# A change to a kernel

A Trainium2 kernel in raw Bass. Each change is traced through the code before it is run; then its result is given, and at the end why.

## The inputs

From the reference program:

~~~python
D_MODEL = 1024
BATCH = 1
SEQ = 256
DEPTH = 2
N_MEM = 256
D_FF = 2816
EPS = 1e-6
GLA_HEADS = 4
GLA_DK = D_MODEL // 2 // GLA_HEADS
GLA_DV = D_MODEL // GLA_HEADS
GLA_GATE_RANK = 16
GLA_GATE_TAU = 16.0
GLA_CHUNK = 64
MLA_HEADS = 8
MLA_Q_RANK = 384
MLA_KV_RANK = 256
MLA_NOPE = 128
MLA_ROPE = 64
MLA_DV = 128
ROPE_BASE = 10000.0
Q_BLOCK = 128
MEM_HEADS = 4
MEM_DH = 128
MEM_Q_WIDTH = MEM_HEADS * MEM_DH
MIX_WIDTH = D_MODEL + MEM_Q_WIDTH
GLA_WIDTHS = (GLA_HEADS * GLA_DK, GLA_HEADS * GLA_DK, GLA_HEADS * GLA_DV,
              GLA_GATE_RANK, GLA_HEADS * GLA_DV, MEM_Q_WIDTH)
GLA_IN = sum(GLA_WIDTHS)
GLA_SPLITS = tuple(int(c) for c in np.cumsum(GLA_WIDTHS)[:-1])
MLA_WIDTHS = (MLA_Q_RANK, MLA_KV_RANK, MLA_ROPE, MEM_Q_WIDTH)
MLA_IN = sum(MLA_WIDTHS)
MLA_SPLITS = tuple(int(c) for c in np.cumsum(MLA_WIDTHS)[:-1])
N_GLA = (DEPTH + 1) // 2
N_MLA = DEPTH // 2
DEPTH_2 = 1
D_MIX = D_MODEL
D_LRU = D_MIX // 2
LRU_HEADS = 8
CONV_WIDTH = 4
LRU_C = 8.0
def setup_inputs(seed=0):
    out = dict(first_inputs(seed))
    for name, value in second_inputs(seed + 1).items():
        if name != "x":
            out[name + "_2"] = value
    return out
def setup_inputs(seed=0):
    import zlib
    import numpy as np
    out = dict(_drawn_inputs(seed))
    spreads = {}
    factors = {'ffn1_norm': 3.083,
     'ffn2_norm': 3.936,
     'mem_norm': 7.709,
     'memq_norm': 8.0,
     'memk_norm': 8.0,
     'gla_out_norm': 4.093,
     'mla_q_norm': 8.0,
     'mla_kv_norm': 8.0,
     'mla_qn_norm': 8.0,
     'mla_qr_norm': 8.0,
     'mla_kn_norm': 8.0,
     'mla_kr_norm': 8.0,
     'norm1_g_2': 4.01,
     'conv_b_2': 3.542,
     'lru_ba_f_2': 29.041,
     'lru_bx_f_2': 27.014,
     'lru_ba_b_2': 33.028,
     'lru_bx_b_2': 21.443,
     'norm2_g_2': 4.974,
     'normf_g_2': 22.856}
    for name, (base, spread) in spreads.items():
        noise = np.random.default_rng([zlib.crc32(name.encode()), seed]).standard_normal(out[name].shape)
        drawn = base * np.exp(spread * noise) if base else spread * noise
        out[name] = __import__('jax').numpy.asarray(drawn.astype(out[name].dtype))
    for name, factor in factors.items():
        out[name] = (out[name] * factor).astype(out[name].dtype)
    return out
~~~

## The kernel

This version passes the check below. Parts that the changes do not touch are left out, as marked.

~~~python
from contextlib import ExitStack
import concourse.bass as bass
from concourse import mybir
import numpy as np
ALU = mybir.AluOpType
ACT = mybir.ActivationFunctionType
AX = mybir.AxisListType
F32 = mybir.dt.float32
F32R = mybir.dt.float32r
BF16 = mybir.dt.bfloat16
I32 = mybir.dt.int32
P = 128
D = 1024
KD = D // P
T = 256
TT = T // P
# ... lines 17 to 19 left out
CW = 256
NCH = FF // CW
N_EVEN, N_ODD = (NCH + 1) // 2, NCH // 2
NFFN = 4
# ... lines 24 to 28 left out
MEMW = EH * EDH
CAT = (D + MEMW) // P
DL = 512
CT = DL // P
CONV = 4
LRU_C = 8.0
NE, CAP, FE = 16, 32, 2048
WIDES = 11
RING = 9
WARM = 3
NJ = P // CAP
SLOT = 2048
# ... lines 41 to 46 stand in the diff
    for name, n in names:
        VROW[name] = at
        at += n
    return at
NVA = _pack([("ffn1", 16), ("ffn2", 16), ("mix", 16), ("mem", 16), ("norm1", 8), ("norm2", 8), ("gla_b", 4),
# ... lines 52 to 58 stand in the diff
    c = np.zeros((P, NCONST), np.float32)
    i = np.arange(P)
    c[:, C_ID:C_ID + P] = np.eye(P)
    c[:, C_ONES:C_ONES + P] = 1.0
    c[:, C_BLK:C_BLK + P] = (i[:, None] // ROPE) == (i[None, :] // ROPE)
# ... lines 64 to 94 left out
def program(nc, A, out):
    ctx = ExitStack()
    with ctx:
        def sem(name):
            return ctx.enter_context(nc.semaphore(name))
# ... lines 100 to 104 left out
        keep, keep_at = place("keep", 52736 - 10 * SLOT - ARENA)
# ... lines 106 to 114 left out
        xT = words(KD * T).rearrange("p (k t) -> p k t", k=KD)
        xn = words(TT * D).rearrange("p (t d) -> p t d", t=TT)
# ... lines 117 to 120 left out
        memhat = words(KD * T).rearrange("p (k t) -> p k t", k=KD)
        memT = words(KD * T).rearrange("p (k t) -> p k t", k=KD)
        cst = words(NCONST)
        ident, ones = cst[:, C_ID:C_ID + P], cst[:, C_ONES:C_ONES + P]
# ... lines 125 to 130 stand in the diff
        small = words(256)
        rrow = words(T)
        x = xnT.rearrange("p k t -> p (k t)").rearrange("p (t d) -> p t d", t=TT)
        sq = xn.rearrange("p t d -> p (t d)")
        xs = sq.rearrange("p (k t) -> p k t", k=KD)
        up_sb = sq[:, 2 * T:4 * T].rearrange("p (j t) -> p j t", j=2)
        rcol = small[:, 28:30]
# ... lines 138 to 153 left out
        ps = ctx.enter_context(nc.psum_tensor("ps", [P, 8, HALF], F32))
        def bank(b):
            return ps[:, b, :]
        ybank = ps[:, 4:8, :].rearrange("p (t h) n -> p t h n", t=TT)
        def yT(k):
            return ps[:, 4 + k // 2, (k % 2) * T:(k % 2 + 1) * T]
# ... lines 160 to 203 left out
        x_ready = sem("x_ready")
# ... lines 205 to 209 left out
        wout_used = sem("wout_used")
        tile_done = sem("tile_done")
        act_out = sem("act_out")
        dve_out = sem("dve_out")
# ... lines 214 to 218 left out
        y_bank = sem("y_bank")
        nsq_done = sem("nsq_done")
# ... lines 221 to 223 left out
        r_done = sem("r_done")
# ... lines 225 to 271 left out
        four_low = sem("four_low")
        odd_zero = sem("odd_zero")
        four_fold = sem("four_fold")
        lru_full = sem("lru_full")
# ... lines 276 to 282 stand in the diff
        r_exp = sem("r_exp")
        r_aff = sem("r_aff")
        onehot_ready = sem("onehot_ready")
        gx_done = sem("gx_done")
        gx_half = sem("gx_half")
        xe_half = sem("xe_half")
        moe_ready = [sem(f"moe_ready{i}") for i in range(WIDES)]
        moe_used = sem("moe_used")
        xe_ready = sem("xe_ready")
# ... lines 292 to 308 left out
        def plan(name, bnk, eng):
            count[eng] += 1
            where[name] = (len(order), bnk, eng, count[eng])
            order.append(name)
        def done(name):
            return where[name][0] + 1
        def out_of(name):
            _, _, eng, n = where[name]
            return (act_out if eng == "act" else dve_out), n
        def tbank(name):
            return bank(where[name][1])
# ... lines 320 to 428 left out
            plan(f"lg{i}", 4 + i, "dve")
        for i in range(CT):
            plan(f"fa{i}", i, "dve")
        for i in range(CT):
# ... lines 433 to 444 stand in the diff
        for name in order:
            b = where[name][1]
            prev[name] = seen.get(b)
# ... lines 448 to 464 left out
        def mix_slot_free(eng, n):
# ... lines 466 to 468 left out
            if what.startswith("wout"):
                i = (*WOUT, WOUT2)[int(what[-1])].index(i)
                eng.wait_ge(wout_used, (0, CAT // 2, CAT)[("wout0", "wout1", "wout2").index(what)] + i + 1)
# ... lines 472 to 487 left out
            eng.wait_ge(tile_done, done(task))
# ... lines 489 to 538 left out
        def flat(ap):
            return ap.rearrange("p a b -> p (a b)")
# ... lines 541 to 544 left out
        PAR = (0, 0, 1, 1)
# ... lines 546 to 588 left out
        ehid, ehT = [flat(xT)[:, i * HALF:(i + 1) * HALF] for i in (2, 3)]
        esilu = ehid
        eout = flat(xT)[:, 0:2 * HALF].rearrange("p (h n) -> p h n", h=2)
        E0 = 8 * SLOT
        aff = v3(E0, TT, NE)
        slot_rows = v3(E0 + 32, TT, NE + 1)
        S1 = v3(E0 + 72, TT, CAP)
        sge = v3(E0 + 136, TT, P)
        pe_T = v3(E0 + 392, TT, P)
        work = rrow
# ... lines 599 to 605 stand in the diff
        sel, mean_part = cst[:, C_SEL:C_SEL + NE + 1], cst[:, C_PART:C_PART + CAP]
        gain2 = small[:, 240:240 + KD]
        mhalf = small[:, 248:248 + TT]
        mem_rows = slot(8).rearrange("p (t d) -> p t d", t=TT)
# ... lines 610 to 616 left out
        def filled(f, c, b):
            before = sum(N_EVEN if PAR[g] == b else N_ODD for g in range(f))
            return before, c - (b ^ PAR[f])
        def gu_landed(eng, f, c, b):
            before, k = filled(f, c, b)
            eng.wait_ge(gu_ready[b], 32 * (before + 1) - 16 * (b == 0) + k * 16)
        def dn_landed(eng, f, c, b):
            before, k = filled(f, c, b)
            eng.wait_ge(dn_ready[b], 16 * (before + 1) + k * 8)
        @block.sync
        def _(sp):
            def w8(w, c0, n):
                return w.rearrange("(k p) n -> p k n", p=P)[:, :, c0:c0 + n]
            def gu_loads(f, c, b):
# ... lines 631 to 633 left out
                if f % 2 and isinstance(c, int) and c == 1:
                    sp.wait_ge(wout_used, (3, CAT // 2 + 3)[f // 2])
# ... lines 636 to 639 left out
            def dn_load(f, c, b):
                wd = A[f"ffn{f % 2 + 1}_w_down"][f // 2]
                after(sp, dn_used, f, c)
                if f % 2 and isinstance(c, int) and c == 1:
                    sp.wait_ge(wout_used, (CAT // 2, CAT)[f // 2])
# ... lines 645 to 649 left out
            def ffn_loads(f):
                p = PAR[f]
                if f == 0:
                    gu_loads(0, 0, p)
                    sp.dma_start(cst[:, P:NCONST], A["const"][:, P:NCONST]).then_inc(const_loaded, 16)
# ... lines 655 to 743 left out
            for i in range(12):
# ... lines 745 to 760 left out
                if i in (5, 7, 8, 9):
                    sp.wait_ge(wout_used, CAT + (1, None, 2, 3, 4)[i - 5])
# ... lines 763 to 781 left out
            for t in range(TT):
                for h, ready in ((1, out_done), (0, out_act)):
                    sp.wait_ge(ready, t + 1)
                    sp.dma_start(out[0][t * P:(t + 1) * P, h * HALF:(h + 1) * HALF],
                                 xn[:, t, h * HALF:(h + 1) * HALF]).then_inc(stored, 16)
# ... lines 787 to 800 left out
        pieces = []
# ... lines 802 to 837 left out
        E_1 = ("e1", EH, False, D // P, 160, EH)
        M_1 = ("m", MH, True, 0, 96, 2 * EH)
        def stat(at, h, i):
            return small[:, at + 8 * h + i:at + 8 * h + i + 2]
# ... lines 842 to 847 stand in the diff
                if prev[name] is not None:
                    pe.wait_ge(*out_of(prev[name]))
            def end(ins):
                ins.then_inc(tile_done, 1)
            def fed(n, b):
                pe.wait_ge(xnT_dve, 4 * n + b + 1)
            def mean_square(n, to):
                pe.wait_ge(sum_done, n + 1)
                return pe.matmul(to[:, 0:T], mean, sq[:, 0:T], start=True, stop=True)
            def zero_y():
                for b in range(4, 8):
                    pe.matmul(bank(b), zero_bf[0:1, 0:P], zero_bf[0:1, :], start=True, stop=False,
                              skip_group_check=True)
            def ffn(f):
# ... lines 862 to 867 left out
                def gate_up_first(b):
                    if f:
                        pe.wait_ge(gu_split, NCH * f * 2 + 2)
                    for k in range(KD if f else 0):
                        if k % 2 == 0:
                            fed(n, k // 2)
                        for j in range(2):
                            for i in range(2):
                                y = ps[:, 2 * b + j, i * T:(i + 1) * T]
                                for m, (w_, x_) in enumerate(terms(b, i, j, k)):
                                    ins = pe.matmul(y, w_, x_, start=(k == i == m == 0), stop=(k == KD - 1 and m == 2),
                                                    skip_group_check=True)
                    for m, i in () if f else ((0, 0), (1, 0), (0, 1), (1, 1), (2, 0), (2, 1)):
# ... lines 881 to 886 left out
                        for k in range(KD):
# ... lines 888 to 893 left out
                            for j in range(2):
                                w_, x_ = terms(b, i, j, k)[m]
# ... lines 896 to 898 left out
                    if f:
                        mean_square(n, bank(4)).then_inc(rsum_done, 1)
# ... lines 901 to 994 left out
            def piece(name):
                _, sq, _, vals, m, _ = pieces[piece_no[name]]
# ... lines 997 to 1006 left out
            def head_turn(kind, h):
                tag, n, causal_, _, _, before = kind
                begin(f"{tag}.tr{h}")
                pe.wait_ge(pn_done, before + h + 1)
# ... lines 1011 to 1017 left out
            def head_values(kind, values, h):
                tag, n, causal_, _, _, before = kind
                begin(f"{tag}.pv{h}")
                pe.wait_ge(*out_of(f"{tag}.tr{h}"))
                for mt in range(TT):
                    q0 = P if causal_ and mt else 0
                    ins = pe.matmul(tbank(f"{tag}.pv{h}")[:, q0:T], values[:, mt, h * P:(h + 1) * P],
                                    pT[:, h % 2, mt * T + q0:(mt + 1) * T], start=(mt == 0), stop=(mt == 1),
                                    skip_group_check=True)
# ... lines 1027 to 1050 left out
            def project_split(L, first, last):
                for n in range(first, last):
                    s = WOUT[L][n]
                    pe.wait_ge(cat_split, L * CAT // 2 + n + 1)
                    w = weights((f"wout{L}", s), 2)
                    for d in range(KD):
                        for j in range(2):
                            k = 2 * s + j
                            wh, wl = [part[:, j, d * P:(d + 1) * P] for part in w]
                            c_h, c_l = [hi(c)[:, k, :] for c in (catT_hi, catT)]
                            for m, (c_, w_) in enumerate(((c_h, wh), (c_l, wh), (c_h, wl))):
                                ins = pe.matmul(yT(d), w_, c_, start=(n == 0 and d % 2 == j == m == 0),
                                                stop=(n == CAT // 2 - 1 and j == 1 and m == 2), skip_group_check=True)
                        if n == CAT // 2 - 1 and d in (1, 3, 5):
# ... lines 1065 to 1082 stand in the diff
            for _ in range(4):
                pe.matmul(bank(0)[:, 0:P], ident, ident, start=True, stop=True)
            for t in range(TT):
                pe.wait_ge(x_loaded[t], 16)
                for k in range(KD):
                    ins = pe.transpose(yT(k)[:, t * P:(t + 1) * P], xn[:, t, k * P:(k + 1) * P], ident)
# ... lines 1089 to 1304 left out
            for i in range(CT):
                begin(f"fa{i}")
                even_, odd_ = tbank(f"fa{i}")[:, 0:P], tbank(f"fa{i}")[:, P:2 * P]
                pe.matmul(even_, four[:, i, 0:P], fc[:, 0:P], start=True, stop=True, skip_group_check=True)
                pe.matmul(odd_, fodd[:, i, :], fc[:, P:2 * P], start=False, stop=False, skip_group_check=True)
                end(pe.matmul(odd_[0:1, :], four[:, i, P:P + 1], fc[:, 0:P], start=False, stop=True, skip_group_check=True))
            for i in range(CT):
                begin(f"fb{i}")
                pe.wait_ge(*out_of(f"fa{i}"))
                for m in range(2):
                    ins = pe.matmul(tbank(f"fb{i}")[:, 0:T], fab[:, i, m * P:(m + 1) * P], fc[:, 2 * P + m * T:2 * P + (m + 1) * T],
                                    start=(m == 0), stop=(m == 1))
                end(ins)
# ... lines 1318 to 1332 stand in the diff
                return ins
            def rows_back(t, h):
# ... lines 1335 to 1362 stand in the diff
                ins = pe.transpose(tbank("s0")[:, t * P:(t + 1) * P], aff[:, t, 0:1].broadcast_to([P, P]), ident)
            end(ins)
            begin("aft")
# ... lines 1366 to 1373 stand in the diff
            def chosen():
                begin("slt")
                pe.wait_ge(r_work, 1)
                for t in range(TT):
                    ins = pe.transpose(tbank("slt")[:, t * NE:(t + 1) * NE], work[0:NE, t * P:(t + 1) * P],
                                       ident[0:NE, 0:NE])
                end(ins)
            def counted():
                begin("cum")
                pe.wait_ge(tri_ready, 1)
                pe.wait_ge(*out_of("slt"))
                for i, (t, m, of) in enumerate(((0, tri, 0), (1, ones, 0), (1, tri, 1))):
                    ins = pe.matmul(tbank("cum")[:, t * NE:(t + 1) * NE], m, mask[:, of, :], start=(i == 0), stop=(i != 1),
                                    skip_group_check=True)
                end(ins)
            def gather(e, pieces=range(KD), first=False):
# ... lines 1390 to 1400 stand in the diff
            def combine(e, h, tiles=range(TT)):
                pe.wait_ge((eo_act, eo_dve)[h], e + 1)
                for t in tiles:
                    ins = pe.matmul(ybank[:, t, h, :], pe_T[:, t, :], eout[:, h, :], start=False, stop=False,
                                    skip_group_check=True)
                    ins.then_inc(y_done if h == 0 or t == 0 else cmb_done, 1)
            def expert(e, n0, q, first=False, third=False):
                def landed_wide(i):
                    n = n0 + i
                    pe.wait_ge(moe_ready[wide_of(n)], 16 * load_turn(n) + (36 // RING * 16 * q if q is not None else 0))
                    return wide(wide_of(n))
                if first:
                    gather(e)
                if q is not None:
                    pe.wait_ge(xe_ready, e + 1)
                for i in range(8):
                    half = i // 4
                    if i == 0 and q is None:
# ... lines 1419 to 1425 stand in the diff
                    if i == 4 and q is not None:
                        pe.wait_ge(peT_ready, e)
                    w = landed_wide(i).rearrange("p (k n) -> p k n", k=2)
                    for kk in range(2):
                        k = 2 * (i % 4) + kk
                        for j in range(NJ):
                            ins = pe.matmul(ps[j * CAP:(j + 1) * CAP, half, :], xe[:, k, :],
                                            w[:, kk, j * HALF:(j + 1) * HALF], start=(k == 0), stop=(k == KD - 1))
                    ins.then_inc(moe_used, 1)
                    if q is None and i in (1, 2):
                        (chosen, counted)[i - 1]()
                pe.wait_ge(eh_done, e + 1)
                for b in range(4):
                    ins = pe.transpose(bank(0)[:, b * P:(b + 1) * P],
                                       ehid.rearrange("p (q b) -> p b q", b=4)[:, b, :], ident)
                ins.then_inc(tr_done, 1)
                pe.wait_ge(sge_ready, e + 1)
                for t in range(TT):
                    ins = pe.transpose(bank(1)[:, t * P:(t + 1) * P], sge[:, t, :], ident)
                ins.then_inc(tr_done, 1)
                if q is not None:
# ... lines 1447 to 1454 left out
                for i in range(8, 12):
# ... lines 1456 to 1469 left out
                    if third and i < 11:
                        for _ in range(2 if i == 8 else 1):
                            pe.matmul(bank(0), ident, xn[:, 0, 0:HALF], start=True, stop=True)
                if not third:
# ... lines 1474 to 1480 stand in the diff
                    expert(3 * q + 1 + r, 12 + 12 * r, q, first=(r == 0), third=(r == 2))
        @block.scalar
        def _(act):
# ... lines 1484 to 1488 left out
            def feed(n, late=True):
                gname, g0 = GAINS[n]
                for b in range(4):
                    act.wait_ge(x_ready, 4 * n + b + 1)
                    if late:
                        for k in (2 * b, 2 * b + 1):
                            ins = act.activation(hi(xnT)[:, k, :], xT[:, k, :], ACT.Copy, scale=vcol(gname, g0 + k))
                        ins.then_inc(xnT_act, 1)
                    squares(b)
            def squares(b):
                act.activation(sq[:, b * 2 * T:(b + 1) * 2 * T], flat(xT[:, 2 * b:2 * b + 2, :]),
                               ACT.Square).then_inc(nsq_done, 1)
            def root(of):
                act.activation(rrow, of, ACT.Sqrt, bias=epsc).then_inc(r_root, 1)
# ... lines 1503 to 1534 left out
            def ffn(f):
# ... lines 1536 to 1539 left out
                if f == 0:
# ... lines 1541 to 1543 left out
                    for t in range(TT):
                        act.activation(memT[:, 4 * t:4 * t + 4, :], mem_rows[:, t, :], ACT.Square,
                                       accum_out=small[:, 18 + t:19 + t]).then_inc(mem_ssq, 1)
                act.wait_ge(rsum_done, f + 1)
                root(bank(4)[:, 0:T])
                if f == 0:
                    act.wait_ge(mem_ssq, 2)
                    act.activation(small[:, 18:20], small[:, 18:20], ACT.Sqrt, bias=epsc, scale=1.0 / D).then_inc(mem_ssq, 1)
# ... lines 1552 to 1595 left out
            def piece_squares(name):
                i = piece_no[name]
                _, sq, _, vals, _, _ = pieces[i]
# ... lines 1599 to 1604 left out
            def piece_log(name):
                i = piece_no[name]
                _, _, rs, vals, _, inv = pieces[i]
# ... lines 1608 to 1611 left out
            def piece_root(name):
                _, _, rs, vals, _, _ = pieces[piece_no[name]]
# ... lines 1614 to 1626 left out
            def head_exp(kind, i):
                tag, n, causal_, _, at, before = kind
# ... lines 1629 to 1634 left out
            def head_copy(kind, h):
                tag, n, causal_, _, at, before = kind
# ... lines 1637 to 1725 left out
            def gla_squares():
                for t in range(TT):
                    for h in range(GH):
# ... lines 1729 to 1731 left out
                        act.activation(gt1[:, h, :], o_rows[:, t, h * GDV:(h + 1) * GDV], ACT.Square,
                                       accum_out=small[:, 32 + 4 * t + h:33 + 4 * t + h]).then_inc(go_ssq, 1)
# ... lines 1734 to 1829 left out
            act.wait_ge(wout_used, CAT // 2 + 1)
# ... lines 1831 to 1837 left out
            act.dma_start(gain2, A["norm2_g_2"].rearrange("(p k) -> p k", k=KD)).then_inc(gain2_loaded, 16)
# ... lines 1839 to 1850 left out
            for dr in range(2):
# ... lines 1852 to 1856 left out
                act.activation(flat(b_), flat(a_), ACT.Square).then_inc(l_sq, 1)
# ... lines 1858 to 1866 left out
            act.activation(small[:, 46:47], epsc, ACT.Gelu_apprx_tanh)
# ... lines 1868 to 1870 left out
                act.activation(gel[:, i, :], gel[:, i, :], ACT.Gelu_apprx_tanh).then_inc(gel_done, 1)
            for h in range(2):
                split_mix(("wout2", WOUT2[2 + h]))
# ... lines 1874 to 1888 stand in the diff
                act.wait_ge(moe_used, 12 * e + 4)
                act.activation(esilu, bank(0), ACT.Silu).then_inc(es_done, 1)
                act.wait_ge(tr_done, 2 * e + 1)
                act.activation(ehT, bank(0), ACT.Copy).then_inc(hT_ready, 1)
                act.wait_ge(dn_half, e + 1)
                if not first:
                    act.wait_ge(cmb_done, e)
                act.activation(eout[:, 0, :], bank(2), ACT.Copy).then_inc(eo_act, 1)
# ... lines 1897 to 1900 left out
            for n, (h, t) in enumerate((h, t) for h in range(2) for t in range(TT)):
                act.wait_ge(*((cmb_done, NE) if h and t else (y_done, 3 * NE - 2 + n)))
                act.activation(xn[:, t, h * HALF:(h + 1) * HALF], ybank[:, t, h, :], ACT.Square,
                               accum_out=small[:, 16 + 2 * h + t:17 + 2 * h + t]).then_inc(ssq_done, 1)
                if h:
# ... lines 1906 to 1908 left out
                    act.activation(ssq, ssq, ACT.Sqrt, bias=small[:, 16 + t:17 + t], scale=1.0 / D).then_inc(root_done, 1)
            for t in range(TT):
                act.wait_ge(z_done, t + 1)
                act.wait_ge(r_done, NFFN + 3 + t)
                act.activation(xn[:, t, 0:HALF], xn[:, t, 0:HALF], ACT.Copy, scale=small[:, 18 + t:19 + t]).then_inc(out_act, 1)
        @block.vector
        def _(dve):
# ... lines 1916 to 1927 left out
            def take(n, b, factor):
                xs_, y_ = xT[:, 2 * b:2 * b + 2, :], ps[:, 4 + b, :].rearrange("p (k t) -> p k t", k=2)
                if n == 0:
                    dve.wait_ge(x_turned, b + 1)
                    dve.tensor_copy(xs_, y_).then_inc(x_ready, 1)
                else:
                    dve.wait_ge(*y_waits(n)[b])
                    dve.scalar_tensor_tensor(out=xs_, in0=y_, scalar=factor, in1=xs_, op0=ALU.mult,
                                             op1=ALU.add).then_inc(x_ready, 1)
            def feed(n, factor):
                for b in range(4):
                    take(n, b, factor)
                    if b:
                        low(n, b - 1, xT)
                low(n, 3, xT)
# ... lines 1943 to 1945 left out
            def normed(n):
                inverse(n).then_inc(dve_out, 1)
                dve.wait_ge(*out_of(f"R{n}"))
                for b in range(4):
                    dve.tensor_tensor(xs[:, 2 * b:2 * b + 2, :], xT[:, 2 * b:2 * b + 2, :],
                                      rrow.unsqueeze(1).broadcast_to([P, 2, T]), ALU.mult).then_inc(xs_done, 1)
                for b in range(4):
                    low(n, b, xs)
            def split_gu(f, c, b):
                for i in range(2):
                    dve.wait_ge(gu_hi, (c + NCH * f) * 2 + i + 1)
                    dve.tensor_tensor(hi(slot(3 * b + i)), slot(3 * b + i), as32(w_hi(f, b, i)), ALU.subtract).then_inc(gu_split, 1)
            def split_dn(f, c, b):
                dve.wait_ge(dn_hi, c + NCH * f + 1)
                dve.tensor_tensor(hi(slot(3 * b + 2)), slot(3 * b + 2), as32(w_hi(f, b, 2)), ALU.subtract).then_inc(dn_split, 1)
            def split_mix(key):
                dve.wait_ge(mix_hi, split_no[key] + 1)
                dve.tensor_tensor(hi(mslot(key)), mslot(key), as32(mix_hi_part(key)), ALU.subtract).then_inc(mix_split, 1)
# ... lines 1964 to 2057 left out
            def norm_pieces(names):
                for name in names:
                    i = piece_no[name]
                    _, _, rs, vals, _, _ = pieces[i]
# ... lines 2062 to 2066 left out
            def head_max(kind, i):
                tag, n, causal_, cat0, at, before = kind
# ... lines 2069 to 2078 left out
            def head_norm(kind, h):
                tag, n, causal_, cat0, at, before = kind
# ... lines 2081 to 2244 left out
            def squares(name):
                i = piece_no[name]
                _, sq_, _, vals, _, _ = pieces[i]
                for part in parts_of(name):
                    dve.wait_ge(*out_of(part))
                dve.wait_ge(tile_done, done(pieces[i - 2][0]))
                n_ = vals[0][0].shape[-1]
                for j, (v, _) in enumerate(vals):
                    ins = dve.tensor_tensor(sq_[:, j * n_:(j + 1) * n_], v, v, ALU.mult)
                ins.then_inc(sq_done, 1)
# ... lines 2255 to 2363 left out
            def input_gated(dr):
                i_ = lru_bufs(dr)[1]
                dve.wait_ge(*out_of(f"li{dr}3"))
                dve.tensor_tensor(flat(i_), flat(i_), flat(conv), ALU.mult).then_inc(l_ic, 1)
# ... lines 2368 to 2373 left out
            def scaled_input(dr):
# ... lines 2375 to 2377 left out
                dve.tensor_tensor(flat(b_), flat(b_), flat(i_), ALU.mult).then_inc(l_mul, 1)
            def scans(dr, h):
                r_, i_, a_, b_ = lru_bufs(dr)
                dve.wait_ge(l_mul, dr + 1)
                for i in (2 * h, 2 * h + 1):
# ... lines 2383 to 2385 left out
                    dve.tensor_tensor_scan(o, a1, b1, 0.0, ALU.mult, ALU.add).then_inc(l_scan, 1)
            def gated_half(h):
                hf, hb = [lru_bufs(dr)[0][:, 2 * h:2 * h + 2, :] for dr in range(2)]
                dve.wait_ge(l_scan, 4 * h + 4)
                dve.tensor_tensor(hf, hf, hb, ALU.add).then_inc(l_sum, 1)
# ... lines 2391 to 2393 left out
            def low_half(h):
                hf = lru_bufs(0)[0][:, 2 * h:2 * h + 2, :]
                dve.wait_ge(lru_high, h + 1)
                dve.tensor_tensor(hi(mixT)[:, 2 * h:2 * h + 2, :], hf, as32(mixH)[:, 2 * h:2 * h + 2, :], ALU.subtract).then_inc(lru_out, 1)
            def fold():
                dve.wait_ge(odd_zero, 1)
                dve.wait_ge(*out_of("fo3"))
                first, mirrored = four[:, :, 1:P], four[:, :, P + 1:T][:, :, ::-1]
                dve.tensor_tensor(fodd[:, :, 1:P], first, mirrored, ALU.subtract).then_inc(four_fold, 1)
                dve.wait_ge(four_fold, 1)
                dve.tensor_tensor(first, first, mirrored, ALU.add).then_inc(four_fold, 1)
            for i in (5, 2):
                split_mix(("win2", i))
            dve.wait_ge(*out_of("R6"))
            dve.reciprocal(rrow, rrow).then_inc(r_done, 1)
            dve.wait_ge(r_done, NFFN + 1)
# ... lines 2410 to 2440 left out
            split_mix(("wout2", WOUT2[2]))
            scans(1, 1)
            gated_half(1)
# ... lines 2444 to 2452 stand in the diff
            dve.tensor_scalar(rcol.unsqueeze(2), both[:, :, NE:NE + 1], EPS, None, ALU.add).then_inc(r_eps, 1)
            dve.tensor_reduce(small[:, 40:42], both[:, :, 0:NE], AX.X, ALU.max, negate=True).then_inc(dve_out, 1)
# ... lines 2455 to 2481 stand in the diff
                if r == 0:
                    dve.wait_ge(tile_done, done("aft"))
                else:
                    src = w_
                link(dve.max(m8, src))
                ins = dve.match_replace(w_, m8, src, -1.0)
                if r == 0:
                    ins.then_inc(dve_out, 1)
                    dve.wait_ge(*out_of("aft"))
                elif r < CAP // 8 - 1:
                    link(ins)
                else:
                    ins.then_inc(r_work, 1)
            def places():
                dve.wait_ge(tile_done, done("slt"))
                dve.tensor_scalar(flat(mask), tbank("slt")[:, 0:TT * NE], -1.0, None, ALU.is_equal).then_inc(dve_out, 1)
                dve.wait_ge(*out_of("slt"))
                dve.wait_ge(tile_done, done("cum"))
                dve.scalar_tensor_tensor(out=slot_rows[:, :, 0:NE], in0=tbank("cum")[:, 0:TT * NE].rearrange("p (t e) -> p t e", t=TT),
                                         scalar=1.0, in1=mask, op0=ALU.add, op1=ALU.mult).then_inc(dve_out, 1)
            def tokens(e):
                dve.wait_ge(gx_done, e + 1)
                dve.tensor_tensor(xe, bank(1)[:, T:2 * T].rearrange("p (k s) -> p k s", k=KD),
                                  gain2.unsqueeze(2).broadcast_to([P, KD, CAP]), ALU.mult).then_inc(xe_ready, 1)
            def onehot(e):
                dve.tensor_tensor(S1, slot_rows[:, :, bass.ds(e, 1)].broadcast_to([P, TT, CAP]),
                                  iota.unsqueeze(1).broadcast_to([P, TT, CAP]), ALU.is_equal).then_inc(onehot_ready, 1)
            def expert(e, before=True, ahead=False, own=False):
# ... lines 2510 to 2515 left out
                dve.tensor_tensor(ehid, esilu, bank(1), ALU.mult).then_inc(eh_done, 1)
                if ahead:
                    dve.wait_ge(gx_done, e + 2)
                else:
                    dve.wait_ge(tr_done, 2 * e + 2)
                if before:
                    dve.wait_ge(cmb_done, e)
                dve.tensor_copy(flat(pe_T), bank(1)[:, 0:TT * P]).then_inc(peT_ready, 1)
                if ahead:
                    tokens(e + 1)
# ... lines 2526 to 2531 stand in the diff
            dve.wait_ge(gain2_loaded, 16)
# ... lines 2533 to 2544 stand in the diff
            with dve.Fori(0, 5) as q:
                for r in range(3):
                    expert(3 * q + 1 + r, ahead=(r < 2), own=(r == 0))
            dve.wait_ge(normf_loaded, 16)
            for t in range(TT):
                dve.wait_ge(ssq_done, t + 1)
                dve.tensor_scalar(small[:, 16 + t:17 + t], small[:, 16 + t:17 + t], 1.0 / D, EPS, ALU.mult,
                                  ALU.add).then_inc(bias_done, 1)
                dve.tensor_tensor(xn[:, t, 0:HALF], ybank[:, t, 0, :], normf[:, 0:HALF], ALU.mult).then_inc(z_done, 1)
            for t in range(TT):
                root = small[:, 18 + t:19 + t]
                dve.wait_ge(root_done, t + 1)
                dve.reciprocal(root, root).then_inc(r_done, 1)
                dve.wait_ge(r_done, NFFN + 3 + t)
# ... lines 2559 to 2561 left out
        def _(pool):
# ... lines 2563 to 2568 left out
            def split_mix(key):
                pool.wait_ge(mix_hi, split_no[key] + 1)
                pool.wait_ge(mix_split, split_no[key])
                for c in range(0, SLOT, CW):
                    part = slice(c, c + CW)
# ... lines 2574 to 2576 left out
            def norm_sum(n):
                for b in range(1, 4):
                    pool.wait_ge(nsq_done, 4 * n + b + 1)
                    pool_link(pool.tensor_tensor(sq[:, 0:2 * T], sq[:, 0:2 * T], sq[:, 2 * b * T:2 * (b + 1) * T], ALU.add))
                pool.tensor_tensor(sq[:, 0:T], sq[:, 0:T], sq[:, T:2 * T], ALU.add).then_inc(sum_done, 1)
            def mem_gain(L):
# ... lines 2583 to 2586 left out
                pool.tensor_tensor(hi(memT), memT, as32(memH), ALU.subtract).then_inc(memT_done, 1)
# ... lines 2588 to 2596 left out
            pool.wait_ge(tile_done, done("mv0.11"))
# ... lines 2598 to 2620 left out
            pool.wait_ge(lw_zero, 1)
            for m, name in enumerate(("lru_wa_f_2", "lru_wx_f_2", "lru_wa_b_2", "lru_wx_b_2")):
                for h in range(2):
                    src = A[name].rearrange("(c h) i j -> h i c j", h=2)[h]
# ... lines 2625 to 2630 stand in the diff
            pool.tensor_tensor(rw[:, :, 0:NE], rw[:, :, 0:NE], vec[:, VROW["norm2"]:VROW["norm2"] + KD].unsqueeze(2).broadcast_to([P, KD, NE]),
                               ALU.mult).then_inc(rwg_done, 1)
            pool.memset(mhalf, -0.5).then_inc(mhalf_set, 1)
            pool.wait_ge(mhalf_set, 1)
            pool.wait_ge(r_eps, 1)
            pool.tensor_tensor(rcol, rcol, mhalf, ALU.pow).then_inc(r_done, 1)
            def gates(e):
                pool.wait_ge(onehot_ready, e + 1)
                for t in range(TT):
                    ins = pool.tensor_tensor(sge[:, t, :].rearrange("p (j s) -> p j s", s=CAP),
# ... lines 2641 to 2647 left out
def vectors(v):
    def rows(key):
# ... lines 2650 to 2674 left out
    host.update(const=constants(), rope=rope_constants(), four=fourier_constants(), vecs=vectors(host))
# ... lines 2676 to 2684 left out
~~~

## The check

Each version is built for the chip and then run in the instruction-level simulator with its race detector on. The run must end, and the outputs must be finite and agree with the reference within bounds. A version can fail by a data race, a semaphore race, a deadlock, NaN or inf, wrong values, a read of memory that it has not written, or a refusal by the build. The simulator fills memory that was never written with NaN and refuses most reads of bytes that still belong to an earlier tile.

## Change 1, to the kernel above

~~~diff
--- before.py
+++ after.py
@@ -41,6 +41,7 @@
 FFN_SLOTS = 6
 MIX_SLOTS = 4
 NEG = -1.0e30
+TIE = -2.0 ** -126
 VROW = {}
 def _pack(names):
     at = 0
@@ -52,7 +53,7 @@
              ("memq", 2), ("memk", 2), ("mlaq", 3), ("mlakv", 2), ("qn", 1), ("kn", 1), ("kr", 1), ("qr", 1),
              ("conv_w", 16), ("conv_b", 4)])
 NVB = _pack([("ba_f", 4), ("ba_b", 4), ("bx_f", 4), ("bx_b", 4), ("lam_f", 4), ("lam_b", 4)])
-C_ID, C_ONES, C_BLK, C_ROT, C_CAUSAL, C_GMASK, C_IOTA, C_PIDX, C_EPS, C_MEAN, C_SEL, C_PART = 0, 128, 256, 384, 512, 640, 768, 800, 801, 802, 930, 947
+C_ID, C_ONES, C_BLK, C_ROT, C_GMASK, C_CAUSAL, C_MEAN, C_IOTA, C_PIDX, C_EPS, C_SEL, C_PART = 0, 128, 256, 384, 512, 640, 768, 896, 928, 929, 930, 947
 NCONST = 979
 NFOUR = 256 + 2 * T
 def constants():
@@ -125,6 +126,7 @@
         blk, rotm = cst[:, C_BLK:C_BLK + P], cst[:, C_ROT:C_ROT + P]
         causal, gmask = cst[:, C_CAUSAL:C_CAUSAL + P], cst[:, C_GMASK:C_GMASK + P].bitcast(I32)
         mean = cst[:, C_MEAN:C_MEAN + P]
+        earlier = cst[:, C_GMASK:C_MEAN + P]
         iota, pidx, epsc = cst[:, C_IOTA:C_IOTA + CAP], cst[:, C_PIDX:C_PIDX + 1], cst[:, C_EPS:C_EPS + 1]
         vec = words(NVA + NVB)
         lam8 = words(8)
@@ -276,7 +278,7 @@
         lru_high = sem("lru_high")
         lru_out = sem("lru_out")
         tri_ready = sem("tri_ready")
-        low_ready = sem("low_ready")
+        earlier_ready = sem("earlier_ready")
         rank_part = sem("rank_part")
         r_work = sem("r_work")
         r_max = sem("r_max")
@@ -433,12 +435,12 @@
             plan(f"fb{i}", i, "act")
         plan("lo", 0, "dve")
         plan("ls", 3, "dve")
-        plan("xr0", 4, "act")
+        plan("xr0", 4, "dve")
         plan("xr1", 5, "act")
+        plan("xr2", 6, "act")
+        plan("xr3", 7, "act")
         plan("s0", 3, "dve")
         plan("aft", 0, "dve")
-        plan("xr2", 6, "act")
-        plan("xr3", 7, "act")
         plan("slt", 3, "dve")
         plan("cum", 3, "dve")
         prev, seen = {}, {}
@@ -599,7 +601,6 @@
         parts = view(E0 + 136, T)
         mask = v3(E0 + 520, TT, NE)
         tri = view(E0 + 392, P)
-        low_mask = rrow[:, 0:P]
         normf = view(E0 + 648, D)
         xe = v3(E0 + 648 + D, KD, CAP)
         rw = cst[:, C_BLK:C_BLK + 2 * P].rearrange("p (k e) -> p k e", k=KD)
@@ -842,6 +843,8 @@
         def lru_bufs(dr):
             i_ = (mixT, memhat)[dr]
             return (memT, memhat)[dr][:, 0:CT, :], i_[:, CT:KD, :], (mixH, mixT)[dr][:, 0:CT, :], xs[:, CT * dr:CT * (dr + 1), :]
+        def by_feature(i):
+            return xn[:, i // 2, :].rearrange("t (k c) -> t k c", k=KD)[:, :, (i % 2) * P // 2:(i % 2 + 1) * P // 2]
         @block.tensor
         def _(pe):
             def begin(name):
@@ -1065,18 +1068,23 @@
                             ins.then_inc(y_bank, 1)
                     ins.then_inc(wout_used, 1)
             def project_out():
+                def yo(d):
+                    return yT(d) if d < KD - 1 else bank(2)[:, 0:T]
                 for n, s in enumerate(WOUT2):
                     pe.wait_ge(*((four_low, 2 * n + 2) if n < 2 else (lru_out, n - 1)))
                     w = weights(("wout2", s), 2)
                     for d in range(KD):
+                        if n == 0 and d == KD - 1:
+                            pe.wait_ge(*out_of("fb2"))
+                            pe.wait_ge(four_low, 3)
                         for j in range(2):
                             k = 2 * s + j
                             wh, wl = [part[:, j, d * P:(d + 1) * P] for part in w]
                             m_h, m_l = [hi(part)[:, k, :] for part in (mixH, mixT)]
                             for m, (m_, w_) in enumerate(((m_h, wh), (m_l, wh), (m_h, wl))):
-                                ins = pe.matmul(yT(d), w_, m_, start=(n == 0 and d % 2 == j == m == 0),
+                                ins = pe.matmul(yo(d), w_, m_, start=(n == j == m == 0 and (d % 2 == 0 or d == KD - 1)),
                                                 stop=(n == 3 and j == 1 and m == 2), skip_group_check=True)
-                        if n == 3 and d in (1, 3, 5):
+                        if n == 3 and d in (1, 3, 5, 6):
                             ins.then_inc(y_bank, 1)
                     ins.then_inc(wout_used, 1)
             pe.wait_ge(ident_loaded, 16)
@@ -1318,15 +1326,15 @@
             pe.wait_ge(*out_of("lg3"))
             project_out()
             pe.wait_ge(rwg_done, 1)
-            def logits(b):
-                pe.wait_ge(x_ready, 4 * 7 + b + 1)
-                for k in (2 * b, 2 * b + 1):
+            def logits(part, rows):
+                pe.wait_ge(x_ready, 4 * 7 + part + 1)
+                for k in rows:
                     g = k % 4 * CAP
                     pe.matmul(tbank("lo")[g:g + CAP, 0:T], rw[:, k, :], xT[:, k, :], start=(k < 4), stop=False,
                               skip_group_check=True)
-            def mean_squares(b):
-                pe.wait_ge(nsq_done, 4 * 7 + b + 1)
-                for k in (2 * b, 2 * b + 1):
+            def mean_squares(part, rows):
+                pe.wait_ge(nsq_done, 4 * 7 + part + 1)
+                for k in rows:
                     g = k % 4 * CAP
                     ins = pe.matmul(tbank("lo")[g:g + CAP, 0:T], mean_part, sq[:, k * T:(k + 1) * T], start=False,
                                     stop=(k >= 4), skip_group_check=True)
@@ -1335,28 +1343,31 @@
                 begin(f"xr{2 * t + h}")
                 for k in range(4):
                     ins = pe.matmul(tbank(f"xr{2 * t + h}")[:, k * P:(k + 1) * P], xT[:, 4 * h + k, t * P:(t + 1) * P],
-                                    ident, start=(k == 0), stop=False, skip_group_check=True)
+                                    ident, is_transpose=True, start=(k == 0), stop=False, skip_group_check=True)
                 end(ins)
             def keep_warm(n):
                 for _ in range(n):
                     pe.matmul(bank(2)[:, 0:P], ident, ident, start=True, stop=True)
             begin("lo")
-            logits(0)
-            logits(1)
-            mean_squares(0)
-            mean_squares(1)
-            logits(2)
-            mean_squares(2)
-            logits(3)
-            end(mean_squares(3))
+            logits(0, (0, 1))
+            logits(1, (2, 3))
+            mean_squares(0, (0, 1))
+            mean_squares(1, (2, 3))
+            logits(2, (4, 5))
+            mean_squares(2, (4, 5))
+            logits(3, (6,))
+            mean_squares(3, (6,))
+            logits(4, (7,))
+            end(mean_squares(4, (7,)))
             begin("ls")
             pe.wait_ge(*out_of("lo"))
             for t in range(TT):
                 ins = pe.matmul(tbank("ls")[:, t * (NE + 1):(t + 1) * (NE + 1)], parts[:, t * P:(t + 1) * P], sel,
                                 start=(t == 0), stop=True, skip_group_check=True)
             end(ins)
-            rows_back(0, 0)
-            rows_back(0, 1)
+            for t in range(TT):
+                for h in range(2):
+                    rows_back(t, h)
             begin("s0")
             pe.wait_ge(r_aff, 1)
             for t in range(TT):
@@ -1366,8 +1377,6 @@
             for t in range(TT):
                 ins = pe.transpose(tbank("aft")[0:NE, t * P:(t + 1) * P], aff[:, t, :], ident)
             end(ins)
-            rows_back(1, 0)
-            rows_back(1, 1)
             keep_warm(WARM)
             for i in range(4):
                 pe.wait_ge(*out_of(f"xr{i}"))
@@ -1390,11 +1399,11 @@
                 pe.wait_ge(onehot_ready, e + 1)
                 for k in pieces:
                     for t in range(TT):
-                        b = bank(2) if first and k >= 2 else bank(1)
+                        b = bank((1, 3, 2, 2)[k // 2]) if first else bank(1)
                         ins = pe.matmul(b[:, T + k * CAP:T + (k + 1) * CAP], xn[:, t, k * P:(k + 1) * P], S1[:, t, :],
-                                        start=(t == 0 and k in (0, 2 if first else 0)), stop=(t == TT - 1),
+                                        start=(t == 0 and k in ((0, 2, 4) if first else (0,))), stop=(t == TT - 1),
                                         skip_group_check=True)
-                    if first and k == 1:
+                    if first and k in (1, 3):
                         ins.then_inc(gx_half, 1)
                     if k == KD - 1:
                         ins.then_inc(gx_done, 1)
@@ -1419,7 +1428,9 @@
                         pe.wait_ge(*out_of("aft"))
                         pe.wait_ge(xe_half, 1)
                     if i == 1 and q is None:
-                        gather(0, range(4, KD), first=True)
+                        gather(0, range(3, KD), first=True)
+                        pe.wait_ge(xe_half, 2)
+                    if i == 2 and q is None:
                         pe.wait_ge(xe_ready, 1)
                     if i == 0 and q is not None:
                         pe.wait_ge(hT_ready, e)
@@ -1474,7 +1485,7 @@
                     pe.wait_ge(peT_ready, e + 1)
                 combine(e, 0, (1,) if third else range(TT))
                 combine(e, 1)
-            gather(0, range(4), first=True)
+            gather(0, range(3), first=True)
             expert(0, 0, None)
             with pe.Fori(0, 5) as q:
                 for r in range(3):
@@ -1874,15 +1885,20 @@
                 act.wait_ge(lru_full, h + 1)
                 act.activation(hi(mixH)[:, 2 * h:2 * h + 2, :], lru_bufs(0)[0][:, 2 * h:2 * h + 2, :], ACT.Copy).then_inc(lru_high, 1)
             act.activation(small[:, 46:47], epsc, ACT.Exp)
-            feed(7, late=False)
+            for b in range(3):
+                act.wait_ge(x_ready, 4 * 7 + b + 1)
+                squares(b)
+            for k in (KD - 2, KD - 1):
+                act.wait_ge(x_ready, 4 * 7 + k - 2)
+                act.activation(sq[:, k * T:(k + 1) * T], xT[:, k, :], ACT.Square).then_inc(nsq_done, 1)
             act.wait_ge(r_max, 1)
             act.wait_ge(r_done, NFFN + 2)
             for t in range(TT):
                 ins = act.activation(aff[:, t, :], aff[:, t, :], ACT.Exp, scale=rcol[:, t:t + 1],
                                      accum_out=small[:, 42 + t:43 + t])
             ins.then_inc(r_exp, 1)
-            for i in range(4):
-                by_k = xn[:, i // 2, :].rearrange("t (k c) -> t k c", k=KD)[:, :, (i % 2) * P // 2:(i % 2 + 1) * P // 2]
+            for i in range(1, 4):
+                by_k = by_feature(i)
                 evac(f"xr{i}", by_k, tbank(f"xr{i}").rearrange("t (c k) -> t k c", k=KD),
                      scale=rcol[:, i // 2:i // 2 + 1])
             def expert(e, first):
@@ -2444,9 +2460,13 @@
             low_half(1)
             split_mix(("wout2", WOUT2[3]))
             dve.tensor_scalar(tri, causal, -1.0, None, ALU.is_lt).then_inc(tri_ready, 1)
-            dve.tensor_scalar(low_mask, causal, -1.0, None, ALU.is_ge).then_inc(low_ready, 1)
-            for b in range(4):
+            dve.wait_ge(tri_ready, 1)
+            dve.tensor_scalar(causal, causal, -1.0, TIE, ALU.is_ge, ALU.mult).then_inc(earlier_ready, 1)
+            for b in range(3):
                 take(7, b, 1.0)
+            for k, y_ in ((KD - 2, yT(KD - 2)), (KD - 1, bank(2)[:, 0:T])):
+                dve.wait_ge(*((y_bank, 3 * 6 + 4) if k < KD - 1 else (wout_used, CAT + KD // 2)))
+                dve.tensor_tensor(xT[:, k, :], y_, xT[:, k, :], ALU.add).then_inc(x_ready, 1)
             evac("lo", parts)
             both = tbank("ls")[:, 0:TT * (NE + 1)].rearrange("p (t e) -> p t e", t=TT)
             dve.wait_ge(tile_done, done("ls"))
@@ -2455,27 +2475,23 @@
             dve.wait_ge(*out_of("ls"))
             dve.tensor_tensor(aff, both[:, :, 0:NE], small[:, 40:42].unsqueeze(2).broadcast_to([P, TT, NE]),
                               ALU.add).then_inc(r_max, 1)
+            dve.wait_ge(tile_done, done("xr0"))
+            dve.wait_ge(r_done, NFFN + 2)
+            dve.tensor_scalar(by_feature(0), tbank("xr0").rearrange("t (c k) -> t k c", k=KD), rcol[:, 0:1], None,
+                              ALU.mult).then_inc(dve_out, 1)
             dve.wait_ge(r_exp, 1)
             link(dve.reciprocal(small[:, 44:46], small[:, 42:44]))
             dve.tensor_tensor(aff, aff, small[:, 44:46].unsqueeze(2).broadcast_to([P, TT, NE]),
                               ALU.mult).then_inc(r_aff, 1)
             def first_places():
-                s0, junk = tbank("s0")[:, 0:T], flat(xe)
-                dve.wait_ge(low_ready, 1)
+                s0 = tbank("s0")[:, 0:T]
+                dve.wait_ge(earlier_ready, 3)
                 dve.wait_ge(tile_done, done("s0"))
-                for t in range(TT):
-                    own, same = aff[:, t, 0:1], small[:, 48 + t:49 + t]
-                    dve.scalar_tensor_tensor(out=junk[:, t * P:(t + 1) * P], in0=s0[:, t * P:(t + 1) * P], scalar=own, in1=low_mask,
-                                             op0=ALU.is_equal, op1=ALU.mult, accum_out=same).then_inc(rank_part, 1)
-                dve.wait_ge(rank_part, 1)
-                dve.tensor_scalar(flat(sge), s0, aff[:, 0, 0:1], small[:, 48:49], ALU.is_gt, ALU.add,
-                                  accum_out=slot_rows[:, 0, 0:1]).then_inc(rank_part, 1)
-                dve.wait_ge(rank_part, 2)
-                dve.tensor_scalar(junk[:, 0:P], s0[:, 0:P], aff[:, 1, 0:1], small[:, 49:50], ALU.is_ge, ALU.add,
-                                  accum_out=small[:, 50:51]).then_inc(rank_part, 1)
-                dve.wait_ge(rank_part, 4)
-                dve.tensor_scalar(junk[:, P:T], s0[:, P:T], aff[:, 1, 0:1], small[:, 50:51], ALU.is_gt, ALU.add,
-                                  accum_out=slot_rows[:, 1, 0:1]).then_inc(dve_out, 1)
+                for t, junk in enumerate((sge, xe)):
+                    before = earlier[:, P * (1 - t):P * (1 - t) + T]
+                    ins = dve.scalar_tensor_tensor(out=flat(junk), in0=s0, scalar=aff[:, t, 0:1], in1=before, op0=ALU.subtract,
+                                                   op1=ALU.is_gt, accum_out=slot_rows[:, t, 0:1])
+                    ins.then_inc(*((dve_out, 1) if t else (rank_part, 1)))
             m8 = small[0:NE, 56:64]
             def best(r):
                 w_, src = work[0:NE, :], tbank("aft")[0:NE, 0:T]
@@ -2526,6 +2542,7 @@
                 dve.wait_ge(moe_used, 12 * e + 12)
                 dve.tensor_copy(eout[:, 1, :], bank(3)).then_inc(eo_dve, 1)
             first_places()
+            dve.wait_ge(rank_part, 1)
             dve.wait_ge(*out_of("s0"))
             onehot(0)
             best(0)
@@ -2533,12 +2550,14 @@
             dve.wait_ge(gx_half, 1)
             dve.tensor_tensor(xe[:, 0:2, :], bank(1)[:, T:T + 2 * CAP].rearrange("p (k s) -> p k s", s=CAP),
                               gain2[:, 0:2].unsqueeze(2).broadcast_to([P, 2, CAP]), ALU.mult).then_inc(xe_half, 1)
-            for r in range(1, CAP // 8):
-                best(r)
-            dve.wait_ge(gx_done, 1)
-            dve.tensor_tensor(xe[:, 2:KD, :], bank(2)[:, T + 2 * CAP:2 * T].rearrange("p (k s) -> p k s", s=CAP),
-                              gain2[:, 2:KD].unsqueeze(2).broadcast_to([P, KD - 2, CAP]),
-                              ALU.mult).then_inc(xe_ready, 1)
+            best(1)
+            best(2)
+            for k0, k1, b, gathered, taken in ((2, 4, 3, (gx_half, 2), xe_half), (4, KD, 2, (gx_done, 1), xe_ready)):
+                dve.wait_ge(*gathered)
+                dve.tensor_tensor(xe[:, k0:k1, :], bank(b)[:, T + k0 * CAP:T + k1 * CAP].rearrange("p (k s) -> p k s", s=CAP),
+                                  gain2[:, k0:k1].unsqueeze(2).broadcast_to([P, k1 - k0, CAP]), ALU.mult).then_inc(taken, 1)
+                if k0 == 2:
+                    best(3)
             places()
             dve.wait_ge(*out_of("cum"))
             expert(0, before=False)
@@ -2625,6 +2644,9 @@
                     pool.dma_start(lw[64 * h:64 * (h + 1), m, :, 64 * h:64 * (h + 1)], src).then_inc(lw_loaded, 16)
             pool.wait_ge(x_ready, 28)
             norm_sum(6)
+            pool.wait_ge(tile_done, done("R6"))
+            pool.memset(earlier[:, 0:P], TIE).then_inc(earlier_ready, 1)
+            pool.memset(earlier[:, 2 * P:3 * P], 0.0).then_inc(earlier_ready, 1)
             pool.memset(ul[:, :, 0:2], 0.0).then_inc(upad, 1)
             pool.memset(ul[:, :, 2 + T:4 + T], 0.0).then_inc(upad, 1)
             pool.wait_ge(router_loaded, 16)
~~~

### Trace

1. Hunks in order.
- `TIE`; constants reordered: GMASK 512, CAUSAL 640, MEAN 768, IOTA 896, PIDX 928, EPS 929, SEL 930, PART 947.
- `earlier` spans cst columns 512..896.
- `low_ready` becomes `earlier_ready`.
- Plan order becomes lo, ls, xr0..xr3, s0, aft; xr0 moves to DVE.
- `low_mask` goes; `by_feature` comes.
- `project_out` puts d=7 in bank 2, with a fourth `y_bank` increment.
- `logits`/`mean_squares` take five parts.
- `rows_back` uses `is_transpose`, all four before s0.
- `gather` uses banks 1, 3, 2; a wait on `xe_half` 2 is added and the wait on `xe_ready` moves.
- ACT squares split into five; ACT evacuates xr1..3.
- DVE takes split, does xr0, new `first_places`, new xe order.
- Pool memsets GMASK and MEAN columns after R6.

2. Constant layout. 512+128=640, 768, 896, 896+32=928, 929, 930: no overlap. `rw` covers C_BLK 256..512, unchanged. The order GMASK, CAUSAL, MEAN is contiguous, so `earlier` is [P,384]. Lines 64 on of the constants are left out, but the printed ones index by name.

3. Could the memsets overwrite values still needed? `mean` is read by the `mean_square` matmuls; norm 7 uses `mean_part` in C_PART, so R6 is the last norm matmul with it. Pool does `norm_sum(6)`, then `pool.wait_ge(tile_done, done("R6"))`. PE matmuls complete in program order, so the attention pieces and GLA lie before R6. The gmask readers are in omitted lines, but belong to the GLA layer, whose results reach x long before x_ready 28, which Pool also waits for. Deadlock: R6 needs `sum_done` from `norm_sum(6)`, issued just before; the pool work after it (upad, router gain) feeds later stages. Closed as far as printed.

4. In-place causal. `tri` reads it, `dve.wait_ge(tri_ready, 1)` follows, then causal becomes (causal >= -1)*TIE. The increments of `earlier_ready` are Pool 2 and DVE 1, and the only wait asks for all 3, so no different subset can meet it.

5. `first_places` arithmetic. t=0: `earlier[:,128:384]` = causal part, then zeros. t=1: `earlier[:,0:256]` = TIE everywhere for tile 0, then the causal part. For an equal earlier token 0 > -2^-126 counts; for an equal later one 0 > 0 (or > -0.0) does not. The token itself is in the allowed half, as in the removed `low_mask`, so ranks stay 1-based. Could a slightly smaller earlier affinity count? Only if the difference is under 2^-126, which needs affinities near 1e-31 or less; only 32 top tokens matter. The accumulator sums: the removed instruction with op1=mult gave a count through the same output, so op1 does not choose a product. Operands: in0 PSUM, in1 and scalar SBUF; only one tensor is from PSUM.
Junk `sge` and `xe` are both 256 words. `sge` aliases `parts`, last read by ls, before s0 in PE order.
The two accumulators are covered by `rank_part` 1 and `out_of("s0")` before `onehot(0)`. The second junk lands in xe before its real writes, after that wait.

6. `project_out`. Is bank 2 free? Its last planned users are fa2 and fb2; at n=0, d=7 PE waits `out_of("fb2")` and `four_low` 3. n=0 and n=1 already need 2 and 4, so it counts one per i and 3 covers i=2. That value needs nothing from d=7, so no cycle. Start: d=0,2,4,6 in banks 4..7, and d=7 alone in bank 2 with its own start at n=j=m=0. d=1,3,5 share cleared bits.
`y_bank`: six earlier turns of 3 give 18; at n=3, d=1,3,5,6 give 19..22; DVE waits 3*6+4=22 for d=6. d=7 waits `wout_used` CAT+4=16: 6+6+4=16, the last. DVE reading bank 7 while PE writes d=7 in bank 2 is no collision.

7. x and squares counts. x_ready: 28 + 3 takes = 31, k=6 gives 32, k=7 gives 33. ACT waits 29, 30, 31, then 28+6-2... the code is 4*7+k-2, giving 32 and 33. nsq_done rises to 33 likewise. PE: logits(3) waits 32, logits(4) waits 33; mean_squares the same. Order in each 32-row quadrant of bank 0: k<4 starts; the k=6 and k=7 matmuls come last in theirs. `end` sits on the last.

8. Task order. PE ends lo, ls, xr0..3, s0, aft, equal to the plan. dve_out order: evac lo, reduce (ls), xr0, s0, aft, slt, cum; equal. ACT: xr1, xr2, xr3; equal. s0's predecessor in bank 3 stays ls; DVE's last read of ls precedes r_aff, which s0 awaits.

9. xr0 on DVE. It waits `tile_done` xr0 and `r_done` NFFN+2. Pool's r_done comes from `r_eps`, issued by DVE earlier, so no cycle. It overwrites sq columns that the lo matmuls read; xr0 follows lo. Shapes [P,8,64] both. Bank 4 is written by xr0 only after x_ready 33, past every take. PE gathers wait on `out_of(xr0..3)`.

10. `is_transpose=True` with data stationary and ident moving: the Trainium skill gives transpose as out = in.T @ identity, a matmul with transpose mode, fp32 output for fp32 input. k=0 clears the bank's bits; k=1..3 address other columns, so they overwrite. The builder's keyword is not printed, though transposes are already issued through it; no printed line refuses it.

11. Gather banks. First call k=0,1 in bank 1 (gx_half 1), k=2 in bank 3; onehot_ready comes after s0's reads of bank 3 finish. DVE reads bank 1 while PE writes bank 3: different banks. Second call at i=1: k=3 in bank 3 (start false, cleared by k=2; gx_half 2), k=4..7 in bank 2 with start at k=4. DVE reads bank 3 while PE fills bank 2. keep_warm's bank 2 writes come after x_ready 33, so DVE's read of y is finished.
Does `chosen` hit bank 3 too early? PE passes `xe_half` 2, incremented by the bank 3 read itself. Then `r_work` from best(3).

12. Weight steps: i=0 uses k=0,1 (xe_half 1), i=1 uses k=2,3 (xe_half 2), i=2 uses k=4,5 (xe_ready 1). PE at i=1 waits r_work in chosen; DVE reaches best(3) after xe_half 2 and needs gx_done only later, already issued. counted waits slt's output; DVE runs places after xe_ready, which needs gx_done. No cycle. best(0) reads bank 0 before `out_of("aft")`, which i=0 awaits.

13. Weighing: every count and bank closes. The riskiest new access is the d=7 sum in bank 2 against fb2's readers, closed by `pe.wait_ge(*out_of("fb2"))` with `four_low` 3. Second is the mean/gmask memset, closed by the R6 wait. The residue is unseen readers and the transpose keyword. The forecast is a pass.

Verdict before the run: it passes the check (chance of passing: 82 in 100).

### Result

The version passed the check. It also gave the right result on a Trainium2 chip.

## Why change 1 passed

A near version failed with a data race:

~~~text
RaceCondition: Single-core race (core 0)
READ(keep) without proper synchronization with prior op WRITE(keep) which is Activation instruction #572, but this READ is only synchronized with Activation instructions through #571.
Prior Instruction I-8950 : ACT Activation wait:S[tile_done]>=227 out=[dt.float32@keep_set+2112:[[13928, 128], [128, 8], [1, 64]]] in=[dt.float32@ps_set+2560:[[4096, 128], [1, 8], [8, 64]], 0, dt.float32@keep_set+13444:[[13928, 128], [1, 1]], 0] func=ActivationFunctionType.Copy  update:S[act_out]++1
[cut]
~~~

From that version to this one (the hunks that bear on the fault; 7 others are left out):

~~~diff
--- before.py
+++ after.py
@@ -843,4 +844,6 @@
             i_ = (mixT, memhat)[dr]
             return (memT, memhat)[dr][:, 0:CT, :], i_[:, CT:KD, :], (mixH, mixT)[dr][:, 0:CT, :], xs[:, CT * dr:CT * (dr + 1), :]
+        def by_feature(i):
+            return xn[:, i // 2, :].rearrange("t (k c) -> t k c", k=KD)[:, :, (i % 2) * P // 2:(i % 2 + 1) * P // 2]
         @block.tensor
         def _(pe):
@@ -1371,5 +1378,7 @@
                 ins = pe.transpose(tbank("aft")[0:NE, t * P:(t + 1) * P], aff[:, t, :], ident)
             end(ins)
-            rows_back(0, 1)
+            keep_warm(WARM)
+            for i in range(4):
+                pe.wait_ge(*out_of(f"xr{i}"))
             def chosen():
                 begin("slt")
@@ -1388,13 +1397,10 @@
                 end(ins)
             def gather(e, pieces=range(KD), first=False):
-                if first and pieces[0] in (0, 4):
-                    for i in ((0, 2), (1, 3))[pieces[0] // 4]:
-                        pe.wait_ge(*out_of(f"xr{i}"))
                 pe.wait_ge(onehot_ready, e + 1)
                 for k in pieces:
                     for t in range(TT):
-                        b = bank(2) if first and k >= 2 else bank(1)
+                        b = bank((1, 3, 2, 2)[k // 2]) if first else bank(1)
                         ins = pe.matmul(b[:, T + k * CAP:T + (k + 1) * CAP], xn[:, t, k * P:(k + 1) * P], S1[:, t, :],
-                                        start=(t == 0 and k in (0, 2 if first else 0)), stop=(t == TT - 1),
+                                        start=(t == 0 and k in ((0, 2, 4) if first else (0,))), stop=(t == TT - 1),
                                         skip_group_check=True)
                     if first and k in (1, 3):
@@ -1895,6 +1898,6 @@
                                      accum_out=small[:, 42 + t:43 + t])
             ins.then_inc(r_exp, 1)
-            for i in (0, 2, 1, 3):
-                by_k = xn[:, i // 2, :].rearrange("t (k c) -> t k c", k=KD)[:, :, (i % 2) * P // 2:(i % 2 + 1) * P // 2]
+            for i in range(1, 4):
+                by_k = by_feature(i)
                 evac(f"xr{i}", by_k, tbank(f"xr{i}").rearrange("t (c k) -> t k c", k=KD),
                      scale=rcol[:, i // 2:i // 2 + 1])
@@ -2473,4 +2476,8 @@
             dve.tensor_tensor(aff, both[:, :, 0:NE], small[:, 40:42].unsqueeze(2).broadcast_to([P, TT, NE]),
                               ALU.add).then_inc(r_max, 1)
+            dve.wait_ge(tile_done, done("xr0"))
+            dve.wait_ge(r_done, NFFN + 2)
+            dve.tensor_scalar(by_feature(0), tbank("xr0").rearrange("t (c k) -> t k c", k=KD), rcol[:, 0:1], None,
+                              ALU.mult).then_inc(dve_out, 1)
             dve.wait_ge(r_exp, 1)
             link(dve.reciprocal(small[:, 44:46], small[:, 42:44]))
~~~

The easiest place to break is the read of `xn` by the first gather. `by_feature(i)` writes columns `(i % 2) * P // 2` onward, 64 wide, in all eight 128-column blocks. So each slice `xn[:, t, k * P:(k + 1) * P]` needs both xr0 and xr1 for t=0, and xr2 and xr3 for t=1. The change splits these writers between DVE (xr0) and ACT (xr1 to xr3). The retained loop `for i in range(4): pe.wait_ge(*out_of(f"xr{i}"))` covers both engines before `gather(0, range(3), first=True)`.

The near version had no such loop. Its gather starting at piece 0 waited only for `(0, 2)`, and xr1 and xr3 were awaited from piece 4. The message's writer reads PSUM offset 2560 = 5 × 512, bank 5, which is xr1. Its output pattern is eight blocks of 64, stride 128, at 2112; that fits an odd half of `xn`. ACT evacuated in order `(0, 2, 1, 3)`, so xr1 follows xr2: being synchronized through #571 but not #572 fits waits on xr0 and xr2 exactly. The reader is cut; likely a matmul of that first gather. The deciding rule, that a read must be synchronized with every prior write of its bytes, comes from the message.

The trace in hindsight. The forecast was right. Step 9 decided the risk that the near run exposes, with "PE gathers wait on out_of(xr0..3)", though without showing that every k slice needs both 64-column halves; step 13 ranked bank 2 above it. The counts hold: x_ready 32 and 33, y_bank 22, wout_used 16, earlier_ready 3. Left-out lines carried step 3 (the gmask readers) and step 6 (what `four_low` counts, the earlier y_bank turns). Step 10 guessed that the builder takes the `is_transpose` keyword. The pass settles that keyword and the build; it shows no race in those steps under the simulator, and the chip run gave the right result.

To carry over. When evacuations that fill interleaved halves of a buffer are moved between engines or reordered, list for each reading slice every writer of its columns, and check that the reader's waits cover each of them, on whichever engine it runs.
